# A change to a kernel

A Trainium2 kernel in raw Bass. Each change is traced through the code before it is run; then its result is given, and at the end why.

## The inputs

From the reference program:

~~~python
D_MODEL = 2048
BATCH = 1
SEQ = 512
DEPTH = 1
GRID_W = 64
NA_HEADS = 16
NA_HEAD_DIM = 64
NA_WIDTH = NA_HEADS * NA_HEAD_DIM
NA_WIN_ROWS = 8
NA_WIN_COLS = 16
NA_QBLOCK_COLS = 16
NA_KBLOCK_COLS = NA_QBLOCK_COLS + NA_WIN_COLS
ML_HEADS = 4
ML_HEAD_DIM = 256
ML_WIDTH = ML_HEADS * ML_HEAD_DIM
ML_CHUNK = 128
CONV_WIDTH = 3
D_FF = 5504
LN_EPS = 1e-5
NEG_BIG = -1e30
DEEPNORM_ALPHA = (2 * DEPTH) ** 0.25
DEEPNORM_BETA = (8 * DEPTH) ** -0.25
IN_SIZES = (3 * NA_WIDTH, ML_WIDTH, ML_WIDTH, ML_WIDTH, ML_WIDTH, 4 * ML_HEADS, 2 * D_MODEL)
IN_WIDTH = sum(IN_SIZES)
IN_SPLIT_POINTS = tuple(int(v) for v in np.cumsum(IN_SIZES)[:-1])
kernel_name = "hybrid_natten_mlstm_convglu_deepnorm"
_drawn_inputs = setup_inputs
def setup_inputs(seed: int = 0) -> dict:
    key = jax.random.key(seed)
    ks = jax.random.split(key, 20)
    f32 = jnp.float32
    nrm = lambda k, shape, sc: jax.random.normal(k, shape, f32) * sc
    L = DEPTH
    return {
        "x": nrm(ks[0], (BATCH, SEQ, D_MODEL), 1.0),
        "w_in": nrm(ks[1], (L, D_MODEL, IN_WIDTH), D_MODEL ** -0.5),
        "na_rpb": nrm(ks[2], (L, NA_HEADS, 2 * NA_WIN_ROWS - 1, 2 * NA_WIN_COLS - 1), 0.1),
        "ml_conv_w": nrm(ks[3], (L, CONV_WIDTH, 2 * ML_WIDTH), CONV_WIDTH ** -0.5),
        "ml_conv_b": nrm(ks[4], (L, 2 * ML_WIDTH), 0.02),
        "ml_igate_b": nrm(ks[5], (L, 2 * ML_HEADS), 0.1),
        "ml_fgate_b": jnp.linspace(3.0, 6.0, 2 * ML_HEADS, dtype=f32)[None, :] + nrm(ks[6], (L, 2 * ML_HEADS), 0.1),
        "ml_norm_w": 1.0 + nrm(ks[7], (L, ML_WIDTH), 0.1),
        "w_branch_na": nrm(ks[8], (L, NA_WIDTH, D_MODEL), NA_WIDTH ** -0.5),
        "w_branch_ml": nrm(ks[9], (L, ML_WIDTH, D_MODEL), ML_WIDTH ** -0.5),
        "w_out": nrm(ks[10], (L, D_MODEL, D_MODEL), D_MODEL ** -0.5 * DEEPNORM_BETA),
        "ln1_g": 1.0 + nrm(ks[11], (L, D_MODEL), 0.1),
        "ln1_b": nrm(ks[12], (L, D_MODEL), 0.02),
        "ffn_w_up": nrm(ks[13], (L, D_MODEL, 2 * D_FF), D_MODEL ** -0.5),
        "ffn_conv_w": nrm(ks[14], (L, CONV_WIDTH, D_FF), CONV_WIDTH ** -0.5),
        "ffn_conv_b": nrm(ks[15], (L, D_FF), 0.02),
        "ffn_w_down": nrm(ks[16], (L, D_FF, D_MODEL), D_FF ** -0.5 * DEEPNORM_BETA),
        "ln2_g": 1.0 + nrm(ks[17], (L, D_MODEL), 0.1),
        "ln2_b": nrm(ks[18], (L, D_MODEL), 0.02),
    }
def setup_inputs(seed=0):
    import zlib
    import numpy as np
    out = dict(_drawn_inputs(seed))
    spreads = {}
    factors = {'na_rpb': 8.0,
     'ml_conv_b': 8.0,
     'ml_igate_b': 46.005,
     'ml_norm_w': 3.755,
     'ln1_b': 2.775,
     'ffn_conv_b': 8.0,
     'ln2_b': 2.856}
    for name, (base, spread) in spreads.items():
        noise = np.random.default_rng([zlib.crc32(name.encode()), seed]).standard_normal(out[name].shape)
        drawn = base * np.exp(spread * noise) if base else spread * noise
        out[name] = __import__('jax').numpy.asarray(drawn.astype(out[name].dtype))
    for name, factor in factors.items():
        out[name] = (out[name] * factor).astype(out[name].dtype)
    return out
~~~

## The kernel

This version passes the check below. Parts that the changes do not touch are left out, as marked.

~~~python
import math
import numpy as np
import concourse.bass as bass
from concourse import mybir
from contextlib import ExitStack
F32 = mybir.dt.float32
F32R = mybir.dt.float32r
ACT = mybir.ActivationFunctionType
ALU = mybir.AluOpType
AX = mybir.AxisListType
P = 128
S = 512
D = 2048
KB = D // P
TT = S // P
# ... lines 16 to 26 left out
ML_H = 4
# ... lines 28 to 45 left out
U_ML = 0
U_NA = U_ML + ML_H * 24
# ... lines 48 to 59 left out
LAST_UNIT = [max(n for n, (b, _, _) in enumerate(BRANCH) if b == m) for m in range(KB)]
OPS = (2, 3, 4, 0, 5, 6, 1)
BANK = (0, 2, 1, 0, 1, 2, 1)
PRODUCT_BANK = (0, 4, 2, 0, 2, 4, 2)
# ... lines 64 to 69 left out
LN_COLS = 256
# ... lines 71 to 105 left out
def do(hooks, u):
    for step in hooks.get(u, ()):
        step()
def plus(*all_hooks):
    out = {}
    for hooks in all_hooks:
        for u, steps in hooks.items():
            out.setdefault(u, []).extend(steps)
    return out
def build(nc, x, w_in, na_rpb, ml_conv_w, ml_conv_b, ml_igate_b, ml_fgate_b, ml_norm_w, w_bna, w_bml,
          w_out, ln1_g, ln1_b, w_up, ffn_conv_w, ffn_conv_b, w_down, ln2_g, ln2_b, consts, out):
    ctx = ExitStack()
    with ctx:
# ... lines 119 to 129 left out
        xt_hi, xt_lo, x_f32 = x_hl[:, 0, :, :], x_hl[:, 1, :, :], x_hl[:, :, :, :].bitcast(F32)
# ... lines 131 to 135 left out
        row_a = sb("row_a", [ML_H, 2, 4, S], 128 * K)
# ... lines 137 to 141 left out
        ex = sb("ex", [ML_H, 2, S], 100 * K)
# ... lines 143 to 153 left out
        vtok_hi = sb("vtok_hi", [P, TT, 258], 176 * K, F32R)
# ... lines 155 to 177 left out
        gq = [[sb(f"gq{n}{q}", [P, 8, P], at * K) for q, at in enumerate(row)]
              for n, row in enumerate(((0, 8, 12, 4), (197, 176, 189, 193)))]
        gw_tiles = [sb(f"gw{n}", [P, 2, 8, P], at * K, F32R) for n, at in enumerate((16, 24, 160))]
        y_raw = [sb(f"y_raw{n}", [P, 4, S], at * K) for n, at in enumerate((168, 181, 64, 72))]
        namask = sb("namask", [P, NJ, 256], 189 * K)
        mb = sb("mb", [P, 8, 256], 160 * K)
        mh = [sb(f"mh{n}", [P, 7, 2, 256], at * K, F32R) for n, at in enumerate((168, 136))]
        mg = [sb(f"mg{n}", [P, 2, S], at * K) for n, at in enumerate((192, 184))]
        mt = sb("mt", [P, 2, S], 196 * K)
        opw = [sb(f"opw{n}", [P, W_PAIRS, 2, 256], at * K, F32R) for n, at in enumerate(W_OP_AT)]
        w_region = [sb(f"w_region{n}", [P, W_PAIRS, 512], at * K) for n, at in enumerate(W_REGION_AT)]
# ... lines 189 to 193 left out
        hs = [sb(f"hs{n}", [P, 8, 256], at * K) for n, at in enumerate((24, 160, 8))]
        quad = [[sb(f"quad{n}{q}", [P, 8, P], (at + 4 * q) * K) for q in range(4)] for n, at in enumerate((144, 168))]
# ... lines 196 to 207 left out
        region = [sb(f"region{n}", [P, PAIRS, 512], at * K) for n, at in enumerate(REGION_AT)]
# ... lines 209 to 211 left out
        x_hi = [sb(f"x_hi{n}", [P, S], at[0] * K, F32R) for n, at in enumerate(X_AT)]
        x_lo = [sb(f"x_lo{n}", [P, S], at[1] * K, F32R) for n, at in enumerate(X_AT)]
        p5b = sb("p5b", [P, 2, 512], 106 * K)
        u2b = sb("u2b", [P, 2, 512], 122 * K)
        racc = [[sb(f"racc{h}{n}", [P, 2, 512], at * K) for n, at in enumerate(row)] for h, row in enumerate(RES_AT)]
# ... lines 217 to 240 left out
        def ml_bank(h, c):
            return 2 * ((3 * h + c) % 2)
# ... lines 243 to 259 left out
        def bank_halves(bank):
            return ps[:, bank, :].rearrange("p (a t) -> p a t", a=2)
# ... lines 262 to 279 left out
        def w_place(n):
            step, rest = divmod(n, 14)
# ... lines 282 to 288 left out
        def left_piece(m):
            if m in (2, 5):
                cols = slice(1024 * (m == 5), 1024 * (m == 5) + 1024)
# ... lines 292 to 294 left out
        def down_place(n):
            step, rest = divmod(n - N_UP - N_LEFT, 21)
# ... lines 297 to 312 left out
        ps = ctx.enter_context(nc.psum_tensor("ps", [P, 8, 512], F32))
# ... lines 314 to 316 left out
        w_quad_in = [sem(f"w_quad_in{n}") for n in range(5)]
        t1_in = [sem(f"t1_in{n}") for n in range(2)]
        gq_in, gt1_in = quad_in, t1_in
        a_op_in = [sem(f"a_op_in{n}") for n in range(7)]
        res_piece_in = [sem(f"res_piece_in{n}") for n in range(4)]
        w_hi_ready, w_lo_ready, unit_used = sem("w_hi_ready"), sem("w_lo_ready"), sem("unit_used")
        names = """cols_done cols_ps const_in conv_a conv_b conv_sg mark e_done em_row exp_fx bank_read free_v gate_rows
            gb_bc gb_in op_hi op_lo op_used t_formed seed_done p5_copied u2_copied c11_done c21_done
            c22_done c12_done conv_done gelu_done mul_done ah_out left_done left_free p5_added
            u2_added y_rows h_evac s_formed a_hi_done a_lo_done hn_out hx_in gx_in h_scaled h_out
            h_own hn_cols_a hn_cols_v hn_done hn_rows ht_ps ident_in link_conv link_mg link_ml
            link_na link_wo link_gates ln_hn ln_std ln_var log_fx mask_in mix_done na_qk_done na_qk_hi na_v7 na_v_done na_vt_ps neg_fx pool_set
            out_done p_done pad_out par_done par_in par_ps pexp_done pt_done pt_ps pv_done pv_free
            qk_done qk_hi_done qk_lo_done qkt_done r_in rmask_done rows_a rscr_out s_done
            smx_done std_done sw_hi_done sw_lo_done table_in v_lo_done var_done vtok_done vtr_done
# ... lines 332 to 337 stand in the diff
        LATER = {"y_stored": ("par_in", 176), "xs_formed": ("xt_ps", 16), "xs_hi_done": ("xt_hi_done", 16), "xs_lo_done": ("xt_lo_done", 16),
                  "g_formed": ("wg_lo_done", 2), "g_hi": ("gate_rows", 2), "g_lo": ("cols_ps", 1), "g_used": ("par_done", 1),
                  "g_seed": ("wg_hi_done", 2), "g_p5": ("em_row", 1), "g_u2": ("exp_fx", 1), "g_u3": ("log_fx", 1),
                  "g_low": ("neg_fx", 1), "g_c22": ("rows_a", 1), "g_c12": ("cols_done", 1), "g_na_sum": ("par_ps", 1),
                  "g_ml_sum": ("pool_set", 5), "y_gated": ("std_done", ML_H), "g_na_sg": ("rmask_done", 4), "g_ml_sg": ("var_done", 4)}
        s.update({n: s[first] for n, (first, _) in LATER.items()})
        FROM = {n: count for n, (_, count) in LATER.items()}
        STARTS_AT_ONE = """w_done qk_done vtr_done y_mul pv_done na_vt_ps mix_done qkt_done pv_free
            free_v bank_read na_qk_done yna_h""".split()
        class Chain:
            def __init__(self, eng, semaphore):
                self.eng, self.sem, self.base, self.k = eng, semaphore, 0, 0
            def loop(self, base):
                self.base, self.k = base, 0
            def __call__(self, instruction):
# ... lines 353 to 358 left out
        def _(sp):
# ... lines 360 to 466 left out
            def spill(p):
                sp.wait_ge(s["a_lo_done"], 16 + p + 1)
                sp.dma_start(a_dram[p], ah[:, :, :, :].rearrange("p o h t -> p (o h t)").bitcast(F32)).then_inc(s["ah_out"], 16)
# ... lines 470 to 476 left out
            rows = lambda j: slice(j * P, (j + 1) * P)
            sp.wait_ge(s["op_lo"], N_W + 7 * (FB - 1))
            sp.dma_start(left_a[:, :, :], w_down[0][LEFT * P:(LEFT + 2) * P, :].rearrange("(b p) c -> p b c", p=P)).then_inc(loaded(5), 16)
            sp.wait_ge(s["ah_out"], 16 * PAIRS * NGROUP)
# ... lines 481 to 504 left out
        def _(pool):
# ... lines 506 to 543 left out
            pool.memset(row_a[:, :, :, :], 0.0).then_inc(s["pool_set"], 1)
# ... lines 545 to 547 left out
            pool.wait_ge(s["rows_a"], 1)
# ... lines 549 to 659 left out
            for c in range(4):
                pool.wait_ge(s["hn_cols_a"], c + 1)
                pool.wait_ge(s["hn_cols_v"], c + 1)
                for a in range(2):
                    cs = slice(a * 1024 + c * LN_COLS, a * 1024 + (c + 1) * LN_COLS)
                    pool.dma_start(hn_dram.rearrange("(t p) c -> p t c", p=P)[:, :, cs], res[:, :, cs]).then_inc(s["hn_out"], 16)
# ... lines 666 to 672 left out
            def load_chunk(c):
                n, t = c // 4, c % 4
                cs, rows = slice(n * 256, (n + 1) * 256), slice(t * P, (t + 1) * P)
# ... lines 676 to 682 left out
                pool.dma_start(hx[:, :], hn_dram[rows, cs]).then_inc(s["hx_in"], 16)
            def store_chunk(c):
                n, t = c // 4, c % 4
                cs, rows = slice(n * 256, (n + 1) * 256), slice(t * P, (t + 1) * P)
                pool.wait_ge(s["h_scaled"], c + 1)
                pool.dma_start(h_dram[rows, cs], hx[:, :]).then_inc(s["h_out"], 16)
# ... lines 689 to 707 left out
            pool.wait_ge(s["ah_out"], 16 * PAIRS * NGROUP)
# ... lines 709 to 734 left out
        def _(act):
            def hi(ub, u8, k):
                if isinstance(ub, int) and (ub < U_MG <= ub + k or ub + k >= U_END):
                    return
                act.wait_ge(weights_in[k % RAW], (u8 + k // RAW + 1) * 16)
                act.wait_ge(unit_used, ub + k + 1)
                nc.scalar.activation(whi[:, k % HL, :], raw[:, k % RAW, :], ACT.Copy).then_inc(w_hi_ready, 1)
            for n, (kb, blocks) in enumerate(X_PIECES):
                cs = slice(kb * P, (kb + blocks) * P)
                act.dma_start(x_tok[:, :, cs], x[0].rearrange("(t p) c -> p t c", p=P)[:, :, cs]).then_inc(x_in[n], 16)
            for n in range(8):
                for kb in range(2 * n, 2 * n + 2):
                    act.wait_ge(s["xt_ps"], kb + 1)
                    nc.scalar.activation(xt_hi[:, kb, :], ps[:, 4 + kb % 4, :], ACT.Copy).then_inc(s["xt_hi_done"], 1)
# ... lines 749 to 756 left out
            def log1p_exp():
                act.wait_ge(s["neg_fx"], 1)
                nc.scalar.activation(ex[:, :, :], ex[:, :, :], ACT.Exp).then_inc(s["exp_fx"], 1)
                act.wait_ge(s["exp_fx"], 1)
                nc.scalar.activation(ex[:, :, :], ex[:, :, :], ACT.Ln, bias=1.0).then_inc(s["log_fx"], 1)
            def exp_minus_m():
                act.wait_ge(s["rows_a"], 1)
                nc.scalar.activation(ex[:, :, :], mrow[:, :, :], ACT.Exp, scale=-1.0).then_inc(s["em_row"], 1)
            def ml_projections(h, hooks, first=0):
                ub, u8 = h * 24 + U_ML, h * 3 + U_ML // 8
                for u in range(24):
                    if u >= first:
                        hi(ub, u8, u + HL)
                    if u in (8, 16):
                        c = u // 8 - 1
                        for b in range(2):
                            act.wait_ge(s["qk_done"], h * 4 + (2 * c + b + 2))
                            nc.scalar.activation((qt_hi, kt_hi)[c][:, b, :], (qt, kt)[c][:, b, :], ACT.Copy).then_inc(s["qk_hi_done"], 1)
                    if u % 8 == 7:
                        c = u // 8
                        act.wait_ge(unit_used, ub + (8 * (c + 1) + HL))
                        if c < 2:
                            for b in range(2):
                                blk = h * 2 + (8 * c + b)
                                act.wait_ge(s["qk_done"], h * 4 + ((1 + b if c else 0) + 1))
                                act.wait_ge(s["qkt_done"], h * 4 + 1)
                                nc.scalar.activation(cv[:, b, :], ps[:, ml_bank(h, c) + b, :], ACT.Identity,
                                                     scale=par[:, bass.ds(blk + (PAR_MLW + 16), 1)],
                                                     bias=par[:, bass.ds(blk + PAR_MLB, 1)]).then_inc(s["conv_a"], 1)
                            for b in range(2):
                                act.wait_ge(s["conv_b"], h * 4 + (2 * c + b + 1))
                                nc.scalar.activation(sg[:, b, :], cv[:, b, :], ACT.Sigmoid).then_inc(s["conv_sg"], 1)
                        else:
                            act.wait_ge(s["vtr_done"], h + 1)
                            nc.scalar.activation(vt[:, :, :], ps[:, ml_bank(h, c):ml_bank(h, c) + 2, :], ACT.Copy).then_inc(s["free_v"], 1)
                    do(hooks, u)
            def mlstm(h):
                def v_token_major():
                    act.wait_ge(s["vtr_done"], h + 2)
                    act.wait_ge(s["pv_done"], h * 4 + 1)
                    nc.scalar.activation(vtok_hi[:, :, 0:256], ps[:, 4:6, :].rearrange("p b (t c) -> p (b t) c", t=2),
                                         ACT.Copy).then_inc(s["vtok_done"], 1)
                def decay(c):
# ... lines 800 to 804 left out
                    for n, (d, tc, dist, slot) in enumerate(work):
                        src = rmask if dist == 0 else rbc
                        e = nc.scalar.activation(wmat[:, d, slot * P:(slot + 1) * P], src[:, d, tc * P:(tc + 1) * P], ACT.Exp,
                                                 bias=bias_s[:, bass.ds(h + ((d * 4 + c) * 4 + dist) * 4, 1)])
# ... lines 809 to 821 left out
            ml_projections(0, {4: [gate_weights], 6: [lambda: act.wait_ge(s["par_done"], 1)], 8: [gate_copy], 10: [log1p_exp], 18: [exp_minus_m]}, first=4)
            for h in range(ML_H - 1):
                ml_projections(h + 1, mlstm(h))
            def na_v(i, hooks, first_out=3):
                ub, u8 = i * 24 + U_NA, i * 3 + U_NA // 8
                for u in range(8):
                    hi(ub, u8, u + HL)
# ... lines 829 to 835 left out
                    do(hooks, u)
            def na_qk(i, pr, hooks):
                ub, u8 = i * 24 + U_NA, i * 3 + U_NA // 8
                b0 = (2, 0)[pr]
                for u in range(8):
                    hi(ub, u8, 8 + 8 * pr + u + HL)
# ... lines 842 to 851 left out
                    do(hooks, u)
# ... lines 853 to 856 left out
            def softmax(i, pr, at):
# ... lines 858 to 867 left out
                return {at + 1: [lambda: exps(0)], at + 2: [lambda: exps(1)], at + 5: [lambda: pt_copy(0)],
                        min(at + 6, 7): [lambda: pt_copy(1)]} if at < 2 else \
                    {at + 1: [lambda: exps(0)], at + 2: [lambda: exps(1)], 7: [lambda: pt_copy(0), lambda: pt_copy(1)]}
            def y_out(i, pr, bank=4):
                act.wait_ge(s["ypv_done"], i * 2 + (pr + 1))
                act.wait_ge(s["y_stored"], FROM["y_stored"] + 16 * (ML_H + 2 * i + pr))
                nc.scalar.activation(by_strip(y_stage[:, :]), strips(ps[:, bank, :])[:, :, :, ::-1],
# ... lines 875 to 878 left out
            def gate_hi(n):
                step, i = divmod(n, 7)
# ... lines 881 to 902 left out
            na_qk(0, 1, plus({1: [lambda: v7_copy(0)]}, softmax(0, 0, 2)))
            for i in range(1, 4):
                sums = range(3 * i - 3, min(3 * i, 8))
                na_v(i, plus({0: [lambda: y_out(i - 1, 0)]}, softmax(i - 1, 1, 1)))
                na_qk(i, 0, plus({1: [lambda: y_out(i - 1, 1)], 3: [lambda: v7_copy(i)]},
                                 {2 * n + 1: [lambda k=k: x_sums_hi(k)] for n, k in enumerate(sums)}))
                na_qk(i, 1, plus(softmax(i, 0, 0), {6: [lambda: gate_hi(0), lambda: gate_hi(1)]} if i == 3 else {}))
# ... lines 910 to 931 left out
            def gate_lows(step):
                act.wait_ge(s["g_used"], FROM["g_used"] + 7 * step + 7)
                act.wait_ge(s["g_c22"], FROM["g_c22"] + step + 1)
                nc.scalar.activation(gate_tile(step), gate_pair(step, slice(256, 512)), ACT.Copy).then_inc(s["g_low"], 1)
# ... lines 936 to 948 left out
            hooks = plus({1: [lambda: y_out(3, 0)]}, {4: tail[1], 9: tail[2], 8: tail[5], 13: tail[6]}, {15: [lambda: y_out(3, 1, 6)]},
                         {7 * (GS - 1) + i: [lambda j=j: y_hi(j) for j in js] for i, js in ((4, (0,)), (5, (1, 2)), (6, (3,)))})
            for step in range(GS):
                for i in range(7):
# ... lines 953 to 969 left out
                    do(hooks, n)
# ... lines 971 to 994 left out
            def operand_hi(n):
# ... lines 996 to 1005 left out
                elif n < N_UP:
                    step, i = divmod(n - N_W, 7)
# ... lines 1008 to 1143 left out
            def ah_hi(p):
                act.wait_ge(s["s_formed"], 16 + p + 1)
                if p:
                    act.wait_ge(s["ah_out"], 16 * p)
# ... lines 1148 to 1208 left out
                act.wait_ge(s["ln_hn"], 1 + h + 1)
                for n in range(4):
                    for t in range(2):
                        tt = 2 * h + t
                        e = nc.scalar.activation(racc[h][n][:, t, :], racc[h][n][:, t, :], ACT.Identity, scale=rstd[:, tt:tt + 1],
                                                 bias=nmu[:, tt:tt + 1])
                    e.then_inc(s["hn_rows"], 1)
            for n in range(BIAS_DMAS):
                act.wait_ge(a_op_in[n], 16 * (W_GROUPS + NGROUP + 1))
                act.dma_start(out_rows(0, n), racc[0][n][:, :, :]).then_inc(s["out_done"], 16)
        @block.vector
        def _(dve):
            def lo(ub, k):
                if isinstance(ub, int) and (ub < U_MG <= ub + k or ub + k >= U_END):
                    return
# ... lines 1224 to 1229 stand in the diff
                    nc.vector.tensor_tensor(xt_lo[:, kb, :], ps[:, 4 + kb % 4, :], xt_hi[:, kb, :].bitcast(F32),
                                            ALU.subtract).then_inc(s["xt_lo_done"], 1)
                lo(U_ML, n)
            glink = Chain(dve, s["link_gates"])
            def columns():
                dve.wait_ge(s["par_ps"], 1)
                for i, w in enumerate((PAR_B1 + 16, 2 * FB, 2 * FB)):
                    ins = nc.vector.tensor_copy(par[:, PAR_OFF[i]:PAR_OFF[i] + w], ps[:, 7, i * P:i * P + w])
                ins.then_inc(s["par_done"], 1)
            def gate_weights():
                dve.wait_ge(s["wg_hi_done"], 1)
                dve.wait_ge(s["ident_in"], 16)
                nc.vector.tensor_tensor(apart(wg_hl, 1), together(wg), apart(wg_hl, 0).bitcast(F32), ALU.subtract).then_inc(s["wg_lo_done"], 1)
                dve.wait_ge(s["pool_set"], 5)
                nc.vector.tensor_tensor(fold[:, 0:P - ML_H], ident[:, 0:P - ML_H], ident[:, ML_H:P], ALU.add).then_inc(s["wg_lo_done"], 1)
            def gate_inputs():
# ... lines 1246 to 1248 left out
                for d in range(2):
                    i_rows, f_rows = slice(32 * d, 32 * d + ML_H), slice(64 + 32 * d, 64 + 32 * d + ML_H)
# ... lines 1251 to 1253 left out
                nc.vector.scalar_tensor_tensor(ex[:, :, :], fx[:, :, :], -1.0, fx[:, :, :], ALU.mult, ALU.min).then_inc(s["neg_fx"], 1)
            def log_sigmoid():
                dve.wait_ge(s["log_fx"], 1)
                glink(nc.vector.scalar_tensor_tensor(lf[:, :, :], fx[:, :, :], 0.0, ex[:, :, :], ALU.min, ALU.subtract))
# ... lines 1258 to 1261 left out
            def chunk_sums(d):
                for c in range(4):
                    cs = slice(c * P, (c + 1) * P)
                    ins = nc.vector.tensor_tensor_scan(way(bl[:, d, cs], d), ones4[:, :], way(lf[:, d, cs], d), 0.0, ALU.mult, ALU.add)
                glink(ins)
                glink(nc.vector.tensor_tensor(row_a[:, d, 0, :], li[:, d, :], bl[:, d, :], ALU.subtract))
            def exponents(d, dist):
                for c in range(4):
                    tc = c + dist if d == 0 else c - dist
                    if 0 <= tc < 4:
                        mid = tc - 1 if d == 0 else tc + 1
                        at = mid * P + P - 1 if d == 0 else mid * P
                        cs = slice(c * P, (c + 1) * P)
                        ins = nc.vector.tensor_scalar(row_a[:, d, dist, cs], row_a[:, d, dist - 1, cs], bl[:, d, at:at + 1], None, ALU.add)
                glink(ins)
            def decay_rows():
                for d in range(2):
                    ins = nc.vector.tensor_tensor(rrow[:, d, :], bl[:, d, :], mrow[:, d, :], ALU.subtract)
                ins.then_inc(s["rows_a"], 1)
            def exponent_columns():
                dve.wait_ge(s["cols_ps"], 1)
                nc.vector.tensor_copy(bias_s[:, :], ps[:, 4, 0:160])
                nc.vector.memset(vtok_lo[:, :, 256:258].bitcast(F32), 0.0)
                nc.vector.memset(vtok_hi[:, :, 256:258].bitcast(F32), 1.0).then_inc(s["cols_done"], 1)
            gate_hooks = {4: [columns], 5: [gate_weights], 9: [gate_inputs], 11: [log_sigmoid, lambda: running_max(0)],
# ... lines 1287 to 1290 left out
                          16: [decay_rows], 21: [exponent_columns]}
# ... lines 1292 to 1294 left out
            def ml_projections(h, hooks, first=0):
                ub = h * 24 + U_ML
                clink.loop(h * 4)
                for u in range(24):
                    if u >= first:
                        lo(ub, u + HL)
                    if u in (8, 16):
                        c = u // 8 - 1
                        for b in range(2):
                            dve.wait_ge(s["qk_hi_done"], h * 4 + (2 * c + b + 1))
                            nc.vector.tensor_tensor((qt_lo, kt_lo)[c][:, b, :], (qt, kt)[c][:, b, :],
                                                    (qt_hi, kt_hi)[c][:, b, :].bitcast(F32), ALU.subtract).then_inc(s["qk_lo_done"], 1)
                    if u in (7, 15):
                        c = u // 8
                        for b in range(2):
                            blk = h * 2 + (8 * c + b)
                            pb = ps[:, ml_bank(h, c) + b, :]
                            dve.wait_ge(s["conv_a"], h * 4 + (2 * c + b + 1))
                            clink(nc.vector.scalar_tensor_tensor(cv[:, b, 1:S], pb[:, 0:S - 1], par[:, bass.ds(blk + PAR_MLW, 1)],
                                                                 cv[:, b, 1:S], ALU.mult, ALU.add))
                            nc.vector.scalar_tensor_tensor(cv[:, b, 0:S - 1], pb[:, 1:S], par[:, bass.ds(blk + (PAR_MLW + 32), 1)],
                                                           cv[:, b, 0:S - 1], ALU.mult, ALU.add).then_inc(s["conv_b"], 1)
                        for b in range(2):
                            dve.wait_ge(s["conv_sg"], h * 4 + (2 * c + b + 1))
                            if b == 0:
                                dve.wait_ge(s["qkt_done"], h * 4 + 1)
                            nc.vector.scalar_tensor_tensor((qt, kt)[c][:, b, :], cv[:, b, :], (1.0, 256 ** -0.5)[c], sg[:, b, :],
                                                           ALU.mult, ALU.mult).then_inc(s["qk_done"], 1)
                    do(hooks, u)
            def mlstm(h):
# ... lines 1325 to 1343 left out
                def v_low():
                    dve.wait_ge(s["vtok_done"], h + 1)
                    nc.vector.tensor_tensor(vtok_lo[:, :, 0:256], ps[:, 4:6, :].rearrange("p b (t c) -> p (b t) c", t=2),
                                            vtok_hi[:, :, 0:256].bitcast(F32), ALU.subtract).then_inc(s["v_lo_done"], 1)
# ... lines 1348 to 1392 left out
            ml_projections(0, gate_hooks, first=4)
            dve.wait_ge(s["const_in"], 16)
            for h in range(ML_H - 1):
                ml_projections(h + 1, mlstm(h))
            nlink = Chain(dve, s["link_na"])
            NA_LINKS = 8
            def na_units(ub, n, hooks):
                for u in range(8):
                    lo(ub, 8 * n + u + HL)
                    do(hooks, u)
            def softmax(i, pr, at):
# ... lines 1404 to 1427 left out
                return {at: [lambda: shifted(0)], at + 1: [lambda: shifted(1)], at + 2: [lambda: divided(0)],
                        at + 3: [lambda: divided(1)]}
# ... lines 1430 to 1459 left out
            def gate_lo(n):
# ... lines 1461 to 1463 left out
                step, i = divmod(n, 7)
# ... lines 1465 to 1471 left out
            na_units(U_NA, 2, plus({0: [lambda: qk_low(0, 0, 0), lambda: qk_low(0, 0, 1)]}, softmax(0, 0, 2), both(0, 1)))
            for i in range(1, 4):
                ub = i * 24 + U_NA
                sums = range(3 * i - 3, min(3 * i, 8))
                na_units(ub, 0, softmax(i - 1, 1, 1))
                na_units(ub, 1, plus({2 * n: [lambda k=k: x_sums(k)] for n, k in enumerate(sums)}, both(i, 0),
                                     {2 * n + 1: [lambda k=k: x_sums_lo(k)] for n, k in enumerate(sums)}))
                na_units(ub, 2, plus(softmax(i, 0, 0), {7: [lambda: gate_lo(0)]} if i == 3 else {}, both(i, 1)))
# ... lines 1480 to 1504 left out
            def na_sum(step):
                dve.wait_ge(s["g_low"], FROM["g_low"] + step + 1)
                nc.vector.tensor_tensor(gate_tile(step), gate_tile(step), gate_pair(step, slice(0, 256)), ALU.add).then_inc(s["g_na_sum"], 1)
# ... lines 1508 to 1527 left out
            hooks = plus({2: tail[0], 4: tail[2], 6: tail[1], 9: tail[3]},
                         {7 * (GS - 1) + i: [lambda j=j: y_lo(j) for j in js] for i, js in ((5, (0,)), (6, (1,)))})
            for step in range(GS):
                for i in range(7):
# ... lines 1532 to 1546 left out
                    do(hooks, n)
# ... lines 1548 to 1558 left out
            def mix(m):
                b0, gates = 2 * (m % 4), mg[m % 2]
# ... lines 1561 to 1565 left out
                nc.vector.tensor_tensor(mt[:, 0, :], ps[:, b0 + 1, :], gates[:, 0, :], ALU.mult)
                link(nc.vector.tensor_tensor(mt[:, 1, :], ps[:, b0, :], gates[:, 1, :], ALU.mult))
# ... lines 1568 to 1578 left out
            for n, (m, _, _) in enumerate(BRANCH):
# ... lines 1580 to 1603 left out
            def operand_lo(n):
# ... lines 1605 to 1609 left out
                elif n < N_UP:
                    step, i = divmod(n - N_W, 7)
# ... lines 1612 to 1835 left out
                        sums((step - 3) // 2)
                    if i in (3, 6) and 3 <= step < 35:
                        residual(step - 3, i == 6)
            left_lo(0)
            c22(FB - 1)
            left_lo(1)
            operand_lo(N_UP)
            c12(FB - 1)
            operand_lo(N_UP + 1)
            gate_sum(FB - 1)
            val_sum(FB - 1)
            operand_lo(N_UP + 2)
            conv(FB - 1)
            product(FB - 1)
            dve.wait_ge(s["mul_done"], FB)
            left_lo(2)
            def left_add(n):
                if n in (1, 2):
                    dve.wait_ge(s["left_done"], n)
                else:
                    dve.wait_ge(s["op_used"], N_UP + (3 if n == 0 else 6))
                dve.wait_ge(res_piece_in[n], 64)
                for h in range(2):
                    b0 = LEFT_BANK[n] + 2 * h
                    ins = nc.vector.scalar_tensor_tensor(racc[h][n][:, :, :], racc[h][n][:, :, :], ALPHA, ps[:, b0:b0 + 2, :], ALU.mult, ALU.add)
                ins.then_inc(s["left_free"], 1)
            operand_lo(N_UP + 3)
            operand_lo(N_UP + 4)
            left_add(1)
            left_add(0)
            operand_lo(N_UP + 5)
            def down_form(step, j, pc):
                first, size = PIECES[pc]
                q11, q12, q22, q21 = [region[r][:, first:first + size, :] for r in REGIONS[step]]
                if j == 0:
                    a, b, op = q12, q11, ALU.add
                elif j == 1:
# ... lines 1873 to 1955 left out
            def half_norm(h):
# ... lines 1957 to 1959 left out
                ts = slice(2 * h, 2 * h + 2)
# ... lines 1961 to 1964 left out
            def y_rows(h, n):
                cs = slice(n * 512, (n + 1) * 512)
                r = racc[h][n][:, :, :]
                dve.wait_ge(s["hn_rows"], 4 * h + n + 1)
                scaled = nc.vector.tensor_tensor(r, r, g2b[:, cs].unsqueeze(1).to_broadcast([P, 2, 512]), ALU.mult)
# ... lines 1970 to 1973 left out
                nc.vector.tensor_tensor(r, r, b2b[:, cs].unsqueeze(1).to_broadcast([P, 2, 512]), ALU.add).then_inc(s["y_rows"], 1)
            half_norm(0)
            c21_down(N_STEPS - 1)
            stats(1, 2, s["c21_done"], N_C + N_STEPS)
            dve.wait_ge(s["gb_bc"], 32)
            y_rows(0, 0)
            half_norm(1)
            for h, n in ((0, 1), (0, 2), (0, 3), (1, 0), (1, 1), (1, 2), (1, 3)):
                y_rows(h, n)
        @block.tensor
        def _(pe):
            mm = nc.tensor.matmul
            def transpose(o, i, rows=P):
                return nc.tensor.transpose(o, i, ident[0:rows, 0:rows])
            def unit_ready(ub, k):
                pe.wait_ge(w_lo_ready, ub + k + 1 + RAW)
            def three(o, a_hi, a_lo, b_hi, b_lo, first, last):
# ... lines 1991 to 1997 stand in the diff
                        cols = slice((2 * kk + o) * P, (2 * kk + o + 1) * P)
# ... lines 1999 to 2004 stand in the diff
                for kk in range(4):
                    kb = 4 * kq + kk
                    cols = slice(kk * P, (kk + 1) * P)
                    last = three(o, whi[:, k % HL, cols], wlo[:, k % HL, cols], act_hi[:, kb, :], act_lo[:, kb, :],
                                 kb == 0, kb == n_kb - 1)
                last.then_inc(unit_used, 1)
            def one_by_four(ub, k, kb, n_kb, bank, act_hi, act_lo, tile_done=None):
                unit_ready(ub, k)
                for t in range(TT):
                    ts = slice(t * P, (t + 1) * P)
                    last = three(ps[:, bank + t, :], act_hi[:, kb, ts], act_lo[:, kb, ts],
                                 whi[:, k % HL, :], wlo[:, k % HL, :], kb == 0, kb == n_kb - 1)
                    if tile_done and t < TT - 1:
                        last.then_inc(tile_done, 1)
                last.then_inc(unit_used, 1)
            def x_columns(n):
                for kb in range(2 * n, 2 * n + 2):
                    for piece, (first, _) in enumerate(X_PIECES):
                        if kb == first:
                            pe.wait_ge(x_in[piece], 16)
                    if kb >= 4:
                        pe.wait_ge(s["xt_lo_done"], kb - 3)
                    for t in range(TT):
                        last = transpose(ps[:, 4 + kb % 4, t * P:(t + 1) * P], x_tok[:, t, kb * P:(kb + 1) * P])
                    last.then_inc(s["xt_ps"], 1)
            def columns():
                pe.wait_ge(s["par_in"], 16 * 11)
                pe.wait_ge(s["xt_lo_done"], KB)
                for i, w in enumerate((PAR_B1 + 16, 2 * FB, 2 * FB)):
                    last = transpose(ps[:, 7, i * P:i * P + w], prow[0:w, i, :], w)
                last.then_inc(s["par_ps"], 1)
            def gates():
                pe.wait_ge(s["wg_lo_done"], 1)
                pe.wait_ge(s["par_done"], 1)
                for kb in range(KB):
                    mm(ps[:, 4, :], wg_hl[:, kb, :], xt_hi[:, kb, :], start=kb == 0, stop=False)
                    last = mm(ps[:, 4, :], wg_hl[:, kb, :], xt_lo[:, kb, :], start=False, stop=kb == KB - 1)
                last.then_inc(s["gate_rows"], 1)
            def fold_gates():
# ... lines 2044 to 2062 stand in the diff
                        pe.wait_ge(s["free_v"], h + 1)
                    elif h or c:
# ... lines 2065 to 2071 stand in the diff
                    pe.wait_ge(s["free_v"], h + 2)
                    pe.wait_ge(s["y_mul"], h * 2 + 1)
                    for b in range(2):
                        for c in range(TT):
                            last = transpose(ps[:, 4 + c // 2, (c % 2) * 256 + b * P:(c % 2) * 256 + (b + 1) * P],
                                             vt[:, b, c * P:(c + 1) * P])
                    last.then_inc(s["vtr_done"], 1)
                def scores(c):
                    if c == 0:
                        pe.wait_ge(s["qk_lo_done"], h * 4 + 4)
                        pe.wait_ge(s["pv_free"], h * 4 + 1)
                    if c >= 2:
                        pe.wait_ge(s["w_done"], h * 4 + c)
                    for b in range(2):
                        cs = slice(c * P, (c + 1) * P)
                        last = three(ps[:, 6 + c % 2, :], kt_hi[:, b, cs], kt_lo[:, b, cs], qt_hi[:, b, :], qt_lo[:, b, :],
                                     b == 0, b == 1)
                    last.then_inc(s["qkt_done"], 1)
                def values(tc):
# ... lines 2091 to 2095 left out
                        pe.wait_ge(s["pv_free"], h * 4 + tc)
                    for d in range(2):
                        cs = list(range(tc + 1)) if d == 0 else list(range(tc, 4))
                        for c in cs:
                            slot = FWD_AT[c] + tc - c if d == 0 else BWD_AT[c] + tc
                            block = slice(slot * P, (slot + 1) * P)
                            last = three(ps[:, b0 + d, 0:258], wmat_hi[:, d, block], wmat_lo[:, d, block],
                                         vtok_hi[:, c, :], vtok_lo[:, c, :], c == cs[0], c == cs[-1])
                    last.then_inc(s["pv_done"], 1)
                def y_feature_major():
                    pe.wait_ge(s["hn_done"], h + 1)
                    for b in range(2):
                        for tc in range(4):
                            last = transpose(ps[:, 4 + b, tc * P:(tc + 1) * P], htok[:, tc, b * P:(b + 1) * P])
                        last.then_inc(s["yps_done"], 1)
# ... lines 2111 to 2119 stand in the diff
            def na_v(i, hooks):
                for k in range(8):
                    if k % 4 == 0:
                        if isinstance(i, int):
                            pe.wait_ge(s["conv_b"], 4 * ML_H)
                        else:
                            pe.wait_ge(s["na_qk_done"], i * 4 + k // 4)
                    four_by_one(i * 24 + U_NA, k, k % 4, KB, ps[:, k // 4, :], xt_hi, xt_lo)
                    do(hooks, k)
            def na_qk(i, pr, hooks):
                for k in range(8):
                    if pr and k % 4 == 0:
                        pe.wait_ge(s["na_v_done"], i * 2 + (k // 4 + 1))
                    four_by_one(i * 24 + U_NA, 8 + 8 * pr + k, k % 4, KB, ps[:, (2, 0)[pr] + k // 4, :], xt_hi, xt_lo)
                    do(hooks, k)
# ... lines 2135 to 2144 left out
            def attend(i, pr, at):
                def na_scores():
# ... lines 2147 to 2149 left out
                    for j in range(NJ):
                        queries = slice(P * j, P * (j + 1))
                        keys = slice(ROWS * KSTART[j], ROWS * KSTART[j] + 256)
                        for q, k, first in ((qk_hi, qk_hi, True), (qk_hi, qk_lo, False), (qk_lo, qk_hi, False)):
                            for hh in range(2):
                                hp = slice(64 * hh, 64 * hh + 64)
                                last = mm(ps[:, 4 + 2 * hh + j // 2, (j % 2) * 256:(j % 2) * 256 + 256],
# ... lines 2157 to 2165 left out
                return {at: [na_scores], at + 4: [lambda: probabilities(0)], at + 5: [lambda: probabilities(1)]}
            def na_values(i, pr, bank=4):
                pe.wait_ge(s["pt_done"], i * 4 + (2 * pr + 2))
                for j in range(NJ):
                    tiles = ((0, 1), (4, 5), (5, 6), (2, 3))[j]
                    for half in range(2):
                        for hh in range(2):
                            last = mm(ps[64 * hh:64 * hh + 64, bank, j * P:(j + 1) * P],
# ... lines 2174 to 2180 left out
            na_qk(0, 1, plus({0: [lambda: v_tiles(0)]}, attend(0, 0, 2)))
            with pe.Fori(1, 4) as i:
                na_v(i, plus({0: [lambda: na_values(i - 1, 0)]}, attend(i - 1, 1, 1)))
                na_qk(i, 0, {1: [lambda: na_values(i - 1, 1)], 2: [lambda: v_tiles(i)]})
                na_qk(i, 1, attend(i, 0, 0))
            def gate_block(n, k, part):
                step, i = divmod(n, 7)
                bank, a = gate_bank(step, BANK[i]), x_op(OPS[i], k)
                if part == 0:
                    return mm(bank_halves(bank), gw(n)[:, 0, k, :], a, start=i < 2 and k == 0, stop=False, skip_group_check=True)
                return mm(ps[:, bank, 0:256], gw(n)[:, 1, k, :], a[:, 0, :], start=False, stop=k == 7, skip_group_check=True)
            na_values(3, 0)
            tail = attend(3, 1, 0)
            hooks = plus({0: tail[0], 5: tail[4], 10: tail[5]}, {12: [lambda: na_values(3, 1, 6)]})
            for step in range(GS):
                for i in range(7):
# ... lines 2197 to 2220 left out
                    do(hooks, n)
# ... lines 2222 to 2237 left out
            def add_three(o, a_hi, a_lo, b_hi, b_lo, first, last):
                mm(o, a_hi, b_hi, start=first, stop=False, skip_group_check=True)
                mm(o, a_hi, b_lo, start=False, stop=False, skip_group_check=True)
                return mm(o, a_lo, b_hi, start=False, stop=last, skip_group_check=True)
            for step in range(W_STEPS):
                for i in range(7):
                    o, bank = OPS[i], PRODUCT_BANK[i]
                    for pc in range(2):
# ... lines 2246 to 2261 left out
                        for kk in range(2):
                            k = 2 * pc + kk
                            for t in range(2):
                                ts = slice(t * P, (t + 1) * P)
                                last = add_three(ps[:, bank + t, :], opw[o][:, k, 0, ts], opw[o][:, k, 1, ts],
                                                 dw[:, n % 3, 0, kk, :], dw[:, n % 3, 1, kk, :], i < 2 and k == 0, k == W_PAIRS - 1)
                        last.then_inc(s["op_used"], 1)
            def spin(count):
                w = uw[:, N_W % 3, 0, :, :]
                for _ in range(count):
                    mm(ps[:, 0, :], w[:, 0, :], w[:, 0:4, :].rearrange("p k c -> p (k c)"), start=True, stop=True, skip_group_check=True)
# ... lines 2273 to 2287 left out
            def up_block(n, k, part):
                step, i = divmod(n - N_W, 7)
                bank, a = 3 * (step % 2) + BANK[i], aop[:, OPS[i], k, :, :]
                if part == 0:
                    return mm(ps[:, bank, :], uw[:, n % 3, 0, k, :], a.rearrange("p h t -> p (h t)"),
                              start=i < 2 and k == 0, stop=False, skip_group_check=True)
                return mm(ps[:, bank, 0:256], uw[:, n % 3, 1, k, :], a[:, 0, :], start=False, stop=k == 7, skip_group_check=True)
            pe.wait_ge(s["op_lo"], N_W + 2)
            for k in range(8):
                if k >= 5:
                    for _ in range(8):
                        mm(ps[:, 4, :], uw[:, N_W % 3, 0, k - 1, :], aop[:, OPS[0], k - 1, :, :].rearrange("p h t -> p (h t)"),
# ... lines 2300 to 2330 left out
            def left_tiles(n, b, q, kk):
                for t in range(TT):
                    ts = slice(t * P, (t + 1) * P)
                    last = three(ps[:, LEFT_BANK[n] + t, :], x_hi[b][:, ts], x_lo[b][:, ts], dw[:, q % 3, 0, kk, :], dw[:, q % 3, 1, kk, :],
                                 b == 0, b == 2)
                return last
            for m in range(N_LEFT):
# ... lines 2338 to 2350 left out
                if m in (2, 5):
                    first_n, last_n = ((1, 0), (2, 3))[m == 5]
                    left_tiles(first_n, 2, q, first_n % 2).then_inc(s["left_done"], 1)
# ... lines 2354 to 2358 left out
            for step in range(N_STEPS):
                for i in range(7):
                    o, bank = OPS[i], PRODUCT_BANK[i]
                    for pc in range(3):
# ... lines 2363 to 2379 left out
                        for kk in range(size):
                            k = first + kk
                            for t in range(2):
                                ts = slice(t * P, (t + 1) * P)
                                last = add_three(ps[:, bank + t, :], aopb[o][:, k, 0, ts], aopb[o][:, k, 1, ts],
                                                 dw[:, q % 3, 0, kk, :], dw[:, q % 3, 1, kk, :], i < 2 and k == 0, k == PAIRS - 1)
# ... lines 2386 to 2417 left out
~~~

## The check

Each version is built for the chip and then run in the instruction-level simulator with its race detector on. The run must end, and the outputs must be finite and agree with the reference within bounds. A version can fail by a data race, a semaphore race, a deadlock, NaN or inf, wrong values, a read of memory that it has not written, or a refusal by the build. The simulator fills memory that was never written with NaN and refuses most reads of bytes that still belong to an earlier tile.

## Change 1, to the kernel above

~~~diff
--- before.py
+++ after.py
@@ -332,6 +332,7 @@
             w_done wg_hi_done wg_in wg_lo_done m_out xt_hi_done xt_lo_done xt_ps y_mul
             yhi_done ylo_done yna_h yps_done ypv_done""".split()
         s = {n: sem(n) for n in names}
+        s["warm"] = s["ah_out"]
         g_out = (s["ident_in"], x_in[0])
         g_in, y_in = (s["wg_in"], s["mask_in"]), (s["const_in"], s["rscr_out"], s["pad_out"], s["gb_in"])
         Y_FROM = (16, 16, 48, 64)
@@ -1224,6 +1225,7 @@
                 dve.wait_ge(w_hi_ready, ub + k + 1)
                 nc.vector.tensor_tensor(wlo[:, k % HL, :], raw[:, k % RAW, :], whi[:, k % HL, :].bitcast(F32),
                                         ALU.subtract).then_inc(w_lo_ready, 1)
+            nc.vector.memset(vtok_hi[:, 0:2, 0:256].bitcast(F32), 0.0).then_inc(s["warm"], 1)
             for n in range(8):
                 for kb in range(2 * n, 2 * n + 2):
                     dve.wait_ge(s["xt_hi_done"], kb + 1)
@@ -1991,7 +1993,7 @@
                 mm(o, a_hi, b_hi, start=first, stop=False)
                 mm(o, a_hi, b_lo, start=False, stop=False)
                 return mm(o, a_lo, b_hi, start=False, stop=last)
-            def two_by_two(ub, k, ko, bank, act_hi, act_lo):
+            def two_by_two(ub, k, ko, bank, act_hi, act_lo, between=None):
                 unit_ready(ub, k)
                 for kk in range(2):
                     for o in range(2):
@@ -1999,6 +2001,8 @@
                         kb = 2 * ko + kk
                         last = three(ps[:, bank + o, :], whi[:, k % HL, cols], wlo[:, k % HL, cols],
                                      act_hi[:, kb, :], act_lo[:, kb, :], kb == 0, kb == KB - 1)
+                        if between and not (kk and o):
+                            between(2 * kk + o)
                 last.then_inc(unit_used, 1)
             def four_by_one(ub, k, kq, n_kb, o, act_hi, act_lo):
                 unit_ready(ub, k)
@@ -2044,19 +2048,19 @@
                 pe.wait_ge(s["wg_hi_done"], 2)
                 pe.wait_ge(s["wg_lo_done"], 2)
                 mm(ps[:, 4, :], fold[:, :], gate_parts[:, :], start=True, stop=True).then_inc(s["gate_rows"], 1)
-            def exponent_columns():
-                pe.wait_ge(s["rows_a"], 1)
-                pe.wait_ge(s["em_row"], 1)
-                for d in range(2):
-                    for c in range(4):
-                        cs = slice(c * P, (c + 1) * P)
-                        for dist in range(4):
-                            at = ((d * 4 + c) * 4 + dist) * 4
-                            transpose(ps[:, 4, at:at + 4], row_a[:, d, dist, cs], ML_H)
-                        at = 128 + (d * 4 + c) * 4
-                        last = transpose(ps[:, 4, at:at + 4], ex[:, d, cs], ML_H)
-                last.then_inc(s["cols_ps"], 1)
-            def ml_projections(h, hooks, ahead={}):
+            def exponent_columns(n):
+                if n == 0:
+                    pe.wait_ge(s["rows_a"], 1)
+                    pe.wait_ge(s["em_row"], 1)
+                d, c = divmod(n, 4)
+                cs = slice(c * P, (c + 1) * P)
+                for dist in range(4):
+                    at = (n * 4 + dist) * 4
+                    transpose(ps[:, 4, at:at + 4], row_a[:, d, dist, cs], ML_H)
+                last = transpose(ps[:, 4, 128 + n * 4:132 + n * 4], ex[:, d, cs], ML_H)
+                if n == 7:
+                    last.then_inc(s["cols_ps"], 1)
+            def ml_projections(h, hooks, ahead={}, within={}):
                 ub = h * 24 + U_ML
                 for c in range(3):
                     if c == 1:
@@ -2065,7 +2069,7 @@
                         pe.wait_ge(s["conv_b"], h * 4 + c)
                     for k in range(8):
                         do(ahead, 8 * c + k)
-                        two_by_two(ub, 8 * c + k, k, ml_bank(h, c), xt_hi, xt_lo)
+                        two_by_two(ub, 8 * c + k, k, ml_bank(h, c), xt_hi, xt_lo, within.get(8 * c + k))
                         do(hooks, 8 * c + k)
             def mlstm(h):
                 def v_token_major():
@@ -2111,9 +2115,14 @@
                 return {0: [v_token_major, lambda: scores(0)], 1: [lambda: scores(1)], 3: [lambda: scores(2)], 4: [lambda: scores(3)],
                         7: [lambda: values(0)], 8: [lambda: values(1)], 9: [lambda: values(2)], 10: [lambda: values(3)],
                         14: [y_feature_major]}
+            pe.wait_ge(s["warm"], 1)
+            for _ in range(9):
+                mm(ps[:, 3, 0:256], vtok_hi[:, 0, 0:128], vtok_hi[:, 1, 0:256], start=True, stop=True)
+                mm(ps[:, 3, 256:512], vtok_hi[:, 0, 0:128], vtok_hi[:, 1, 0:256], start=True, stop=True)
             pe.wait_ge(s["ident_in"], 16)
-            ml_projections(0, {8: [gates], 9: [fold_gates], 20: [exponent_columns]},
-                           plus({0: [lambda: x_columns(0)]}, {k: [lambda k=k: x_columns(k + 1)] for k in range(7)}, {7: [columns]}))
+            ml_projections(0, {8: [gates], 9: [fold_gates]},
+                           plus({0: [lambda: x_columns(0)]}, {k: [lambda k=k: x_columns(k + 1)] for k in range(7)}, {7: [columns]}),
+                           {21 + u: lambda n, u=u: exponent_columns(3 * u + n) if 3 * u + n < 8 else None for u in range(3)})
             pe.wait_ge(s["cols_done"], 1)
             for h in range(ML_H - 1):
                 ml_projections(h + 1, mlstm(h))
~~~

### Trace

1. The diff, in order.
- `s["warm"] = s["ah_out"]`: a second name for a semaphore that already exists.
- One DVE `memset` of `vtok_hi[:, 0:2, 0:256]`, incrementing `warm` by 1.
- `two_by_two` takes `between`, called after sub-blocks 0, 1 and 2 of its four.
- PE `exponent_columns` becomes eight pieces (bank 4, `row_a`, `ex`, `cols_ps`). `ml_projections` takes `within`.
- PE waits on `warm` and issues 18 matmuls into bank 3 from `vtok_hi`.
- Head 0 moves the columns from after unit 20 to the inside of units 21 to 23.

2. The alias. The visible increments of `ah_out` are the spill DMAs, `.then_inc(s["ah_out"], 16)`. The visible waits are `act.wait_ge(s["ah_out"], 16 * p)` and the waits of SP and Pool on `16 * PAIRS * NGROUP`. The diff leaves all of them as they were. Can the extra 1 release one early?
- With whole increments the values run 1, 17, 33. The wait for 16 at p = 1 needs the first spill, because 1 < 16. The wait for 16p after p - 1 spills sees 16p - 15, so it still needs spill p. The final wait needs every spill.
- Counted in single steps, the answer differs. The Trainium skill's DMA page says that each participating engine posts its own +1 and that only the full 16 shows landed data. With the offset, 15 of the last 16 are enough. The page also asks for a semaphore that is 0 at its first DMA use. On silicon this is a weakness. Under a check that adds a DMA's 16 in one step, no threshold is met early. The printed code does not show which way the simulator counts, so this stays a residual risk.

3. Can a spill, instead of the memset, meet `pe.wait_ge(s["warm"], 1)`? A spill waits for `a_lo_done`, 16 + p + 1, in the up-projection stage. PE passes the `warm` wait before any projection, and all of that data descends from PE output. The wait therefore precedes every spill, and only the memset can meet it.

4. The memset. `vtok_hi` has 4 × 258 × 4 = 4128 bytes a partition at 176 K. Rows 0 and 1, columns 0 to 255, are written as zeros. The matmuls read `vtok_hi[:, 0, 0:128]` and `vtok_hi[:, 1, 0:256]`, both inside what was written, so no NaN is read. The `.bitcast(F32)` form also appears on this tile in `vtok_hi[:, :, 256:258].bitcast(F32)`, and the matmul operands keep the tile's F32R type. Shapes: stationary [128,128], moving [128,256], output [128,256]. This fits.

5. Who else holds 176 K at that time? The printed neighbours there (`gq[1][1]`, `mh[0]`, the second `quad` row) belong to later stages. The addresses of `x_tok`, `raw` and `prow` are left out, so an overlap with the early loads cannot be excluded on the page. No printed line shows one.

6. The next writer of those columns is ACT in `v_token_major`, after `vtr_done` at h + 2 and `pv_done`. `vtr_done` starts at one, so h = 0 needs a real PE increment. That increment comes from transposes issued after the warm matmuls, and the Trainium skill's tensor engine page says matmuls complete in program order. The reads therefore finish before the overwrite. The DVE memset of columns 256 to 257 touches other bytes.

7. Bank 3. Each warm matmul has `start=True, stop=True`, so no group stays open; clearing the bank's bits on the second half hurts nothing that accumulates. For head 0, `ml_bank(0, c)` gives 0, 2, 0, so bank 3 is next used at c = 1, where `kb == 0` starts its group afresh. `x_columns` uses banks 4 to 7. No other engine is seen touching bank 3 before ACT reads the c = 1 result. This closes.

8. Piece count. `not (kk and o)` admits (0,0), (0,1) and (1,0), hence n = 0, 1, 2. Unit 21 gives pieces 0, 1, 2; unit 22 gives 3, 4, 5; unit 23 gives 6, 7 and then None for 8. Each of 0 to 7 occurs once, and piece 7 increments `cols_ps`. Addresses: piece 0, dist 0 lands at 0; piece 5, dist 2 at (20 + 2) × 4 = 88, equal to the old ((1·4+1)·4+2)·4; piece 7's last at 128 + 28 = 156 to 159. DVE copies 0:160. All columns are filled.

9. Does the later `cols_ps` block DVE? Its hook at u = 21 waits for `cols_ps` ≥ 1, which now comes inside PE unit 23. The prologue runs `lo(U_ML, n)` for n = 0 to 7 and the loop resumes at u = 4 with `lo(ub, u + HL)`, so contiguous units mean HL = 4. Before hook 21, DVE has run `lo(ub, 25)`. That needs ACT's `hi` of 25 at u = 21, which waits for the use of unit 21. PE finishes unit 21 after `rows_a` (DVE hook 16) and `em_row` (ACT hook 18), neither of which needs unit 21. Low parts for 22 and 23 are already formed, so PE reaches piece 7, DVE resumes, and `cols_done` follows. There is no cycle.

10. Are `row_a` and `ex` still intact in unit 23? After `em_row` no printed hook rewrites `ex`, and the exponents precede `rows_a`. ACT's `vt` copy at u = 23 waits for all of unit 23 through `unit_used`, hence for the transposes ahead of its last matmul. Pool work after `rows_a` was never ordered against the old transposes by PE position alone. Its lines are left out, but the move removes no visible order.

11. Bank 4 while split. `gate_inputs` (hook 9) feeds the chain that ends in `rows_a`, so its reads come before piece 0. The next PE writer, `v_token_major` of head 0, follows `pe.wait_ge(s["cols_done"], 1)`, after DVE's copy. The groups left open across the pieces lie in banks 0 and 1, so a transpose in bank 4 does not clear their bits.

12. Python details: `within.get(...)` yields None for other units and for later heads, and `u=u` binds per lambda. Nothing fails there.

13. Weighing. The riskiest new access is the increment on `ah_out`. With whole DMA increments, 16p - 15 stays below every `16 * p`. A semaphore race is the next likeliest outcome, if partial completions are modelled. An unseen early overlap at 176 K comes after that. The printed lines carry no certain fault, so a pass is forecast.

Verdict before the run: it passes the check (chance of passing: 66 in 100).

### Result

The version failed with a semaphore race.

~~~text
SemaphoreRace: Activation (I-4932) waits for semaphore $171 ah_out >= 16, which can be met part-way through SP (I-1232) (incremented it to 17): on hardware the wait may pass before all of it has landed.
~~~

## Trying a fix

Step 2 found it: Activation's `16 * p` wait at p = 1 can pass at 16 while SP's spill raises `ah_out` from 1 to 17. `warm` can leave DMA counts; `neg_fx` has one DVE increment, one printed wait, and a `FROM` offset for `g_low`, so all three counts can shift.

~~~diff
--- before.py
+++ after.py
@@ -333,5 +333,5 @@
             yhi_done ylo_done yna_h yps_done ypv_done""".split()
         s = {n: sem(n) for n in names}
-        s["warm"] = s["ah_out"]
+        s["warm"] = s["neg_fx"]
         g_out = (s["ident_in"], x_in[0])
         g_in, y_in = (s["wg_in"], s["mask_in"]), (s["const_in"], s["rscr_out"], s["pad_out"], s["gb_in"])
@@ -340,5 +340,5 @@
                   "g_formed": ("wg_lo_done", 2), "g_hi": ("gate_rows", 2), "g_lo": ("cols_ps", 1), "g_used": ("par_done", 1),
                   "g_seed": ("wg_hi_done", 2), "g_p5": ("em_row", 1), "g_u2": ("exp_fx", 1), "g_u3": ("log_fx", 1),
-                  "g_low": ("neg_fx", 1), "g_c22": ("rows_a", 1), "g_c12": ("cols_done", 1), "g_na_sum": ("par_ps", 1),
+                  "g_low": ("neg_fx", 2), "g_c22": ("rows_a", 1), "g_c12": ("cols_done", 1), "g_na_sum": ("par_ps", 1),
                   "g_ml_sum": ("pool_set", 5), "y_gated": ("std_done", ML_H), "g_na_sg": ("rmask_done", 4), "g_ml_sg": ("var_done", 4)}
         s.update({n: s[first] for n, (first, _) in LATER.items()})
@@ -757,5 +757,5 @@
                 nc.scalar.activation(gate_parts[:, :], ps[:, 4, :], ACT.Copy).then_inc(s["wg_hi_done"], 1)
             def log1p_exp():
-                act.wait_ge(s["neg_fx"], 1)
+                act.wait_ge(s["neg_fx"], 2)
                 nc.scalar.activation(ex[:, :, :], ex[:, :, :], ACT.Exp).then_inc(s["exp_fx"], 1)
                 act.wait_ge(s["exp_fx"], 1)
~~~

`ah_out` again counts only spills. On `neg_fx` the memset gives 1, which releases PE, and the later DVE instruction gives 2, which releases ACT. That second increment follows the PE wait through the gate projection, and `g_low` starts from 2. A left-out wait with a fixed count on `neg_fx` or `g_low` would break this, and an early overlap at 176 K may still be hidden. Both look unlikely, so a pass is expected. Chance of passing: 84 in 100.

The patched version passed the check.

The run confirms that `ah_out` counting only spills passes, with `warm` on `neg_fx`; the patched version was not run on a chip. The patch cures the fault and gives up no part of the change: both memset and warm matmuls stay. `exp_fx` and the later stages keep their order. The shifted wait in `log1p_exp` and the `g_low` offset were not tested apart. That no left-out line has a fixed count on `neg_fx` or `g_low` was assumed.

## Why change 1 failed

The Trainium skill's DMA page decides the case: a DMA's 16 is a count of separate completions, and only the full 16 means that all its data landed. A chip could be harmed: the wait may pass with one share of the spill unfinished, and `ah_hi(1)`, whose writes are left out, would then presumably be free to overwrite `ah` while the DMA still reads it. Before the change `ah_out` counted 16, 32, 48, so each threshold was a whole spill.

The trace in hindsight. Step 2 found the arithmetic, then set it aside: "Under a check that adds a DMA's 16 in one step, no threshold is met early." That whole-increment model was assumed. The page it had just cited says the 16 arrives as separate increments, and the stated check includes a semaphore race. Each printed wait at a multiple of 16 is one short of the matching boundary, which the printed `16 * p` and the increment of 1 show before any run.

Step 2's first bullet, that the wait "still needs spill p", holds only under its own condition of whole increments. Step 13 rests on the same condition with "16p - 15 stays below every `16 * p`"; the arithmetic is right, but it excludes only a release before spill p begins. Its sentence "The printed lines carry no certain fault" was false: the alias, the increment of 1 and the unchanged `16 * p` are all printed. Calling the fault a weakness on silicon and still forecasting a pass was the wrong weighing.

Step 3, that no spill meets the `warm` wait, is sound. The patched version passed with the memset, the warm matmuls and the split columns in place, so no second fault showed.

To carry over. When a new increment is put on a semaphore that counts DMAs in 16s, check every unchanged wait on it. A threshold that is meant to show that a DMA has landed must be at least the count once that DMA and the increments counted before it are complete. An offset of 1 without a shifted threshold lets 15 of the DMA's 16 completions satisfy the wait.
